# A change to a kernel

A Trainium2 kernel in raw Bass. Each change is traced through the code before it is run; then its result is given, and at the end why.

## The inputs

From the reference program:

~~~python
D_MODEL = 1024
BATCH = 1
SEQ = 128
DEPTH = 2
DEC_BATCH = 1
DEC_SEQ = 128
PAST_LEN = 128
GRID_W = 64
N_HEADS = 16
HEAD_DIM = D_MODEL // N_HEADS
D_DECAY_LORA = 64
D_AAA_LORA = 64
D_GATE_LORA = 128
GN_EPS = 64e-5
RMS_EPS = 1e-6
WIN_H = 8
WIN_W = 16
Q_COLS = 16
K_SPAN = Q_COLS + WIN_W
D_FF = 2816
N_EXPERTS = 8
TOP_K = 2
D_FF_EXPERT = 2816
ATTN_SCALE = HEAD_DIM ** -0.5
kernel_name = 'hybrid_rwkv7_natten_flow_step'
~~~

The reference program's inputs, by name, type and shape:

~~~text
x_prompt: float32 [1, 128, 1024]
x_sample: float32 [1, 128, 1024]
state_l0: float32 [1, 2, 16, 64, 64]
cache_k_l1: float32 [1, 16, 128, 64]
cache_v_l1: float32 [1, 16, 128, 64]
c: float32 [1, 1024]
c_ctx: float32 [1024]
l0_mod_w: float32 [1024, 6144]
l0_mod_b: float32 [6144]
l0_norm_mix_pre: float32 [1024]
l0_norm_mix_post: float32 [1024]
l0_norm_ffn_pre: float32 [1024]
l0_norm_ffn_post: float32 [1024]
l0_mu: float32 [6, 1024]
l0_wr: float32 [1024, 1024]
l0_wk: float32 [1024, 1024]
l0_wv: float32 [1024, 1024]
l0_wo: float32 [1024, 1024]
l0_w0: float32 [2, 1024]
l0_w1: float32 [2, 1024, 64]
l0_w2: float32 [2, 64, 1024]
l0_a0: float32 [2, 1024]
l0_a1: float32 [2, 1024, 64]
l0_a2: float32 [2, 64, 1024]
l0_g1: float32 [1024, 128]
l0_g2: float32 [128, 1024]
l0_k_k: float32 [1024]
l0_k_a: float32 [1024]
l0_r_k: float32 [16, 64]
l0_lnx_w: float32 [1024]
l0_lnx_b: float32 [1024]
l0_ffn_wg: float32 [1024, 2816]
l0_ffn_wu: float32 [1024, 2816]
l0_ffn_wd: float32 [2816, 1024]
l1_mod_w: float32 [1024, 6144]
l1_mod_b: float32 [6144]
l1_norm_mix_pre: float32 [1024]
l1_norm_mix_post: float32 [1024]
l1_norm_ffn_pre: float32 [1024]
l1_norm_ffn_post: float32 [1024]
l1_wqkv: float32 [1024, 3072]
l1_wo: float32 [1024, 1024]
l1_rpb: float32 [16, 15, 31]
l1_router_w: float32 [1024, 8]
l1_router_b: float32 [8]
l1_exp_wg: float32 [8, 1024, 2816]
l1_exp_wu: float32 [8, 1024, 2816]
l1_exp_wd: float32 [8, 2816, 1024]
~~~

## The kernel

This version passes the check below. Parts that the changes do not touch are left out, as marked.

~~~python
from contextlib import ExitStack
import concourse.bass as bass
import numpy as np
from concourse import mybir
F32 = mybir.dt.float32
F32R = mybir.dt.float32r
I32 = mybir.dt.int32
ALU = mybir.AluOpType
ACT = mybir.ActivationFunctionType
AX = mybir.AxisListType.X
P = 128
D = 1024
H = 16
N = D // H
# ... lines 15 to 46 left out
EARLY = 4
# ... lines 48 to 100 left out
        self.eng, self.sem, self.before, self.n, self.lead = eng, sem, 0, 0, 0
# ... lines 102 to 106 left out
        self.before, self.n, self.per = self.before + self.n, 0, per
# ... lines 108 to 117 left out
def build(nc, a):
    with ExitStack() as ctx:
# ... lines 120 to 162 left out
        def mod_block(l, m):
            first = 2 * (MIDDLE if l else EARLY)
# ... lines 165 to 167 left out
            s = slot("late", m - 2 * EARLY) if m >= 2 * EARLY else slot(f"mod{l}", m)
# ... lines 169 to 328 left out
        for name, n in (("mod0", 2 * EARLY), ("mod1", 2 * EARLY), ("ffn", FFN_LOADS), ("late", 2 * (MIDDLE - EARLY)),
# ... lines 330 to 337 left out
        def mod_arrived(eng, l, m):
            late = m - 2 * (MIDDLE if l else EARLY)
            if m < 2 * EARLY:
                arrived(eng, f"mod{l}", m)
            elif late < 0:
                arrived(eng, "late", m - 2 * EARLY)
            else:
                turns = sum((x - late) % LATE == 0 for x in range(MOD_LOADS - 2 * EARLY)) if l else 0
                eng.wait_ge(late_full[late % LATE], 16 * (late // LATE + 1 + turns))
        def mod_bank(l, t):
            if t < EARLY:
# ... lines 349 to 366 left out
        def _(sp):
# ... lines 368 to 383 left out
            for m in range(2 * EARLY):
                load("mod0", m, a["w_mod"][0, m])
            sp.dma_start(LORA, a["w_lora"]).then_inc(lora_full, 16)
            for m in range(2 * EARLY, MOD_LOADS):
                late = m - 2 * EARLY
# ... lines 389 to 408 left out
            for m in range(2 * EARLY):
# ... lines 410 to 417 left out
            for late in range(2 * (MIDDLE - EARLY)):
                sp.wait_ge(lo_ready, UNITS["ffn"] + 2 * (FFN_LOADS - 6 + late))
                load("late", late, a["w_mod"][1, 2 * EARLY + late])
# ... lines 421 to 501 left out
        def _(pe):
# ... lines 503 to 509 left out
            def turn(l, t):
                pe.wait_ge(row_sbuf, MOD_TILES * l + t + 1)
                for f in range(4):
                    j = 4 * t + f
                    if t < EARLY:
                        out = PS[4 * l][:, 2 * j:2 * j + 2]
                    else:
                        j -= 4 * EARLY
                        at = 2 * j + (128 if l == 0 else 0)
                        out = PS[7 if l else 0][:, at:at + 2]
                    last = mm(out, ROW[l][t % 2][:, P * f:P * f + P], con("join"), start=True, stop=True)
                last.then_inc(mod_psum, 1)
            def accumulate(l, t):
                if MOD_TILES * l + t >= 2:
                    pe.wait_ge(row_sbuf, MOD_TILES * l + t - 1)
                out = PS[mod_bank(l, t)]
                for half in range(2):
                    m = 2 * t + half
                    mod_arrived(pe, l, m)
                    w = mod_block(l, m)
                    for k in range(4):
                        last = mm(out[MW * k:MW * k + MW, :], COND[:, 4 * half + k], w[:, 512 * k:512 * k + 512],
                                  start=(half == 0), stop=(half == 1))
                    last.then_inc(mod_used, 1)
            def modulation(l, lo, hi):
                for t in range(lo, hi):
                    accumulate(l, t)
                    if t > lo:
                        turn(l, t - 1)
                turn(l, hi - 1)
# ... lines 540 to 590 left out
            def prep_lora(c, p):
                _, w2 = wblock(p)
                pe.wait_ge(prep_act, 4 * c + 1)
                for n in range(2):
                    for e in range(2):
                        rows = slice(N * e, N * e + N)
                        last = mm(PS[4 + e][:, TT * n:TT * n + TT], w2[rows, n], HID[rows, n],
                                  start=True, stop=True)
                last.then_inc(prep_psum, 1)
            def prep_norm(c):
                pe.wait_ge(prep_pool, 3 * c + 1)
                if not (isinstance(c, int) and c == 0):
                    pe.wait_ge(prep_dve, 6 * (c - 1) + 6)
                mm(PS[6][:, 0:TT], HEADS, SQ, start=True, stop=True).then_inc(prep_psum, 1)
# ... lines 605 to 621 left out
            def gram(e, c, p, k):
# ... lines 623 to 625 left out
                for q in (0, 2, 1, 3):
                    if use and q in (0, 2):
                        pe.wait_ge(gram_sbuf, 2 * use - 1 + q // 2)
                    rows, cs = heads(q)
                    out = PS[2 + q // 2][:, 256 * (q % 2):256 * (q % 2) + 256].rearrange("p (k t) -> p k t", k=2)
                    last = mm(out, (BT if k == 1 else KT)[p][rows, e, cs], AR[p][e][rows, :, cs], start=True, stop=True)
# ... lines 632 to 650 left out
            def right_side(c, p):
# ... lines 652 to 654 left out
                for e in range(2):
                    for q in range(4):
                        rows, _ = heads(q)
                        at = 2 * N * e + N * (q % 2)
                        mm(PS[q // 2][:, at:at + N], GK[p][e][:, q, 0], VN[p][:, q % 2, rows],
                           start=True, stop=(q % 2 == 0))
                    for q in (1, 3):
                        rows, cs = heads(q)
                        at = 2 * N * e + N
                        last = mm(PS[q // 2][:, at:at + N], AR[p][e][rows, 0, cs], S0P[p][rows, e], start=False, stop=True)
# ... lines 665 to 675 left out
                for q in range(4):
                    last = mm(PS[e][then, N * q:N * q + N], GB[p][e][first, q, 0, then], U[e][first, q],
                              start=True, stop=True)
                last.then_inc(chain_psum[e], 1)
            def solve2(e, c, p):
                then = HALVES[1 - e]
                pe.wait_ge(chain_sbuf[e], CH * c + 2)
                for q in range(4):
                    last = mm(PS[e][then, 256 + N * q:256 + N * q + N], TR[p][e][then, q], WU[e][then, q],
                              start=True, stop=True)
                last.then_inc(chain_psum[e], 1)
            def outputs(c, p):
                for e in range(2):
                    pe.wait_ge(chain_sbuf[e], CH * c + 3)
                pe.wait_ge(prep_dve, 6 * c + 6)
                if not (isinstance(c, int) and c == 0):
                    pe.wait_ge(gn_root, c)
                for g in range(G):
                    both = [(q, *heads(q)) for q in (g, 2 + g)]
                    for e in range(2):
                        for q, rows, cs in both:
                            mm(PS[7][rows, cs], VN[p][:, g, rows], GK[p][e][:, q, 1], start=(e == 0), stop=False)
                    if g:
                        for e in range(2):
                            for q, rows, cs in both:
                                mm(PS[7][rows, cs], S0P[p][rows, e], AR[p][e][rows, 1, cs], start=False, stop=False)
                    for e in range(2):
                        for q, rows, cs in both:
                            mm(PS[7][rows, cs], U[e][:, q], GB[p][e][:, q, 1], start=False, stop=(e == 1))
                for e in range(2):
                    both = [(hl, slice(N * hl, N * hl + N)) for hl in range(2)]
                    cols = slice(TT + N * e, TT + N * e + N)
                    for hl, rows in both:
                        mm(PS[7][rows, cols], U[e][:, 2 * hl], HATN[p][:, 2 * e, rows], start=True, stop=False)
                    for hl, rows in both:
                        last = mm(PS[7][rows, cols], VN[p][:, 0, rows], HATN[p][:, 2 * e + 1, rows],
                                  start=False, stop=True)
                last.then_inc(gn_psum, 1)
            def gn_mean(c):
                pe.wait_ge(gn_sbuf, 2 * c + 1)
                mm(PS[7][:, 0:TT], HEADS, YT, start=True, stop=True).then_inc(gn_psum, 1)
            def gn_var(c):
                pe.wait_ge(gn_sbuf, 2 * c + 2)
                mm(PS[7][:, 0:TT], HEADS, YQ, start=True, stop=True).then_inc(gn_psum, 1)
            def mix_step(c, p, prep, ahead, tail):
                if prep is not None:
                    prep_lora(*prep)
                if tail:
                    gn_mean(c - 1)
                for n in range(1, 6):
                    for e in range(2):
                        level_z(e, c, p, n)
                    if prep is not None and n == 1:
                        prep_norm(prep[0])
                    if ahead is not None and n > 1:
                        prep_project(*ahead, (n - 2) // 2, n % 2)
                    if tail and n == 2:
                        gn_var(c - 1)
                    for e in range(2):
                        level_d(e, c, p, n)
                    if ahead is not None and n > 3:
                        prep_project(*ahead, 2, n - 4)
                if ahead is not None:
                    prep_gate(ahead[2])
                right_side(c, p)
                if prep is not None:
                    prep_coef(prep[0])
                for n, f in enumerate((solve0, solve1, solve2)):
                    if prep is not None:
                        gram(n % 2, prep[0], prep[1], 1 + n // 2)
                    for e in range(2):
                        f(e, c, p)
                    if prep is not None and n == 0:
                        prep_hat(prep[0])
                if prep is not None:
                    gram(1, prep[0], prep[1], 2)
                outputs(c, p)
            pe.wait_ge(cond_ready, 2)
            pe.wait_ge(con_in, 16)
            norm_sum(1)
# ... lines 756 to 762 stand in the diff
                pe.wait_ge(mixed_ready, n + 1)
# ... lines 764 to 775 stand in the diff
            modulation(0, 8, MOD_TILES)
            prep_coef(0)
            prep_hat(0)
            pe.wait_ge(mod_ready, 2)
            for k in range(1, 3):
                for e in range(2):
                    gram(e, 0, 0, k)
            mix_step(0, 0, (1, 1), (2, 1, 0), False)
            for i in range(2):
                mix_step(2 * i + 1, 1, (2 * i + 2, 0), (2 * i + 3, i + 1, 1), True)
                mix_step(2 * i + 2, 0, (2 * i + 3, 1), (2 * i + 4, i + 2, 0), True)
            mix_step(5, 1, (6, 0), (7, 3, 1), True)
            mix_step(6, 0, (7, 1), None, True)
            mix_step(7, 1, None, None, True)
            gn_mean(7)
            gn_var(7)
            pe.wait_ge(z_ready, C)
            project_out(0, HT)
            modulation(1, 0, EARLY)
            norm_sum(3)
            def gate_up(phase, base, j, s, n, groups):
                def by(parts):
                    def run(w):
                        for g in range(groups):
                            for k in range(2):
                                for i, x in enumerate(parts):
                                    last = mm(PS[2 * (s % 2) + g], x[:, 2 * n + k, T * g:T * g + T],
                                              w[:, 512 * k:512 * k + 512],
                                              start=(n == 0 and k == 0 and i == 0 and len(parts) == 2),
                                              stop=(n == 3 and k == 1 and len(parts) == 1))
                        return last
                    return run
                if phase == "ffn" and s == 0:
                    pe.wait_ge(xhi_quarter, n + 1)
                    pe.wait_ge(xlo_quarter, n + 1)
                unit(phase, gu_unit(s, n), j, by((XHI, XLO)), by((XHI,)))
            def turn_hidden(base, s, groups):
                pe.wait_ge(hm_ready, base + s + 1)
                for g in range(groups):
                    for f in range(2):
                        at = T * (groups * f + g)
                        last = nc.tensor.transpose(PS[2 * (s % 2)][:, at:at + T], HM[:, g, P * f:P * f + P], IDENT)
                last.then_inc(ht_psum, 1)
            def down(phase, base, j, s, f, groups):
                if f == 0:
                    pe.wait_ge(hhi_ready, base + s + 1)
                    pe.wait_ge(hlo_ready, base + s + 1)
                def by(parts):
                    def run(w):
                        for g in range(groups):
                            for half in range(2):
                                for i, h in enumerate(parts):
                                    last = mm(PS[4 + 2 * g + half], h[:, s % 2, f, T * g:T * g + T],
                                              w[:, 512 * half:512 * half + 512],
                                              start=(s == 0 and f == 0 and i == 0 and len(parts) == 2),
                                              stop=(s == NS - 1 and f == 1 and len(parts) == 1))
                        return last
                    return run
                unit(phase, down_unit(s, f), j, by((HHI, HLO)), by((HHI,)))
            def turn_tokens(j):
                pe.wait_ge(xn_full, 16 * j + 16)
                for c in range(C):
                    last = nc.tensor.transpose(PS[6 + c // 4][:, P * (c % 4):P * (c % 4) + P], XN[:, P * c:P * c + P],
                                               IDENT)
                last.then_inc(xt_psum, 1)
            def swiglu(phase, base, h, groups, j=0):
                if phase == "exp":
                    pe.wait_ge(xhi_ready, h + 1)
                    pe.wait_ge(x_split, h + 1)
                for s in range(NS):
                    for n in range(4):
                        gate_up(phase, base, h, s, n, groups)
                        if n == 1 and s:
                            turn_hidden(base, s - 1, groups)
                    if phase == "exp" and s == 1:
                        pe.wait_ge(down_free, j + 1)
                    for f in range(2):
                        if s:
                            down(phase, base, h, s - 1, f, groups)
                        if s == NS - 1 and f == 0:
# ... lines 856 to 915 left out
            accumulate(1, 4)
            turn_outputs(0)
            accumulate(1, 5)
            turn(1, 4)
            norm_sum(5, B[0])
            turn(1, 5)
# ... lines 922 to 938 left out
            def scores(c, p):
# ... lines 940 to 944 left out
                for hl in range(2):
                    rows = slice(N * hl, N * hl + N)
                    for g in range(G):
                        mm(PS[2 + hl][:, P * g:P * g + P], QK[p][rows, 0, T * g:T * g + T],
                           QK[p][rows, 1, T * g:T * g + T], start=True, stop=True)
                    last = mm(PS[2 + hl][:, 2 * P:3 * P], QK[p][rows, 0, T:2 * T], ctx_k[rows],
                              start=True, stop=True)
                last.then_inc(score_psum, 1)
            def attend(c, p, r):
# ... lines 954 to 968 left out
                for hl in range(2):
                    rows = slice(N * hl, N * hl + N)
                    mm(PS[6][rows, 0:T], VA[p][:, 0, rows], PT[:, hl, 0:P], start=True, stop=True)
                    mm(PS[6][rows, T:2 * T], VA[p][:, 1, rows], PT[:, hl, P:2 * P], start=True, stop=False)
                    last = mm(PS[6][rows, T:2 * T], ctx_v[:, rows], PT[:, hl, 2 * P:3 * P], start=False, stop=True)
# ... lines 974 to 983 left out
            modulation(1, MIDDLE, 10)
# ... lines 985 to 992 left out
                if c % 4 == 3:
                    last.then_inc(hn_psum, 1)
            rw = col("router_w").rearrange("p (c e) -> p c e", c=C)
            for g in range(G):
                for c in range(C):
                    last = mm(PS[4][:, NE * g:NE * g + NE], HT[:, c, T * g:T * g + T], rw[:, c],
                              start=(c == 0), stop=(c == C - 1))
            last.then_inc(logit_psum, 1)
            pe.wait_ge(chosen, 1)
            ch = RT["CH"]
            mm(PS[5][:, 0:NE], SEEN[:, 0, 0], ch[:, 0], start=True, stop=True)
            mm(PS[5][:, NE:2 * NE], ONES, ch[:, 0], start=True, stop=False)
            mm(PS[5][:, NE:2 * NE], SEEN[:, 0, 0], ch[:, 1], start=False, stop=True)
            mm(PS[5][:, 2 * NE:3 * NE], ONES, ch[:, 0], start=True, stop=False)
            mm(PS[5][:, 2 * NE:3 * NE], ONES, ch[:, 1], start=False, stop=True).then_inc(place_psum, 1)
            pe.wait_ge(down_free, 1)
            modulation(1, 10, MOD_TILES)
            pe.wait_ge(mod_ready, 6)
            pe.wait_ge(jobs_ready, 1)
            heavies = pe.value_load(JOBI[0:1, NJ:NJ + 1], min_val=NHEAVY, max_val=NHEAVY + NOVER)
            turn_tokens(0)
            def heavy(h, j):
                swiglu("exp", NS * h + NS, h, 1, j)
            heavy(0, 0)
            with pe.Fori(0, 2) as i:
                light(i, 2 * i + 1)
                heavy(i + 1, 2 * i + 2)
            light(2, 5)
            light(3, 6)
            with pe.Fori(NHEAVY - 1, heavies) as h:
                heavy(h, h + NLIGHT)
            turn_outputs(1)
        @block.scalar
        def _(act):
            order = Order(act, act_order)
            fn = nc.scalar.activation
            act.dma_start(COL, a["cols"]).then_inc(col_in, 16)
            act.dma_start(XT, a["x"]).then_inc(x_in, 16)
            act.dma_start(CON, a["cons"]).then_inc(con_in, 16)
            act.wait_ge(col_in, 16)
            act.wait_ge(cond_ready, 1)
            fn(COND[:, :, 0:G], col("cond").rearrange("p (c g) -> p c g", g=G), ACT.Silu).then_inc(cond_ready, 1)
            def split(phase, u, h=0, j=0):
                at = 2 * FFN_LOADS * h + UNITS[phase] + u
                if u % 2 == 0:
                    arrived(act, phase, u // 2, j)
                if not isinstance(at, int) or at >= NBUF:
                    act.wait_ge(hi_used, at - NBUF + 1)
                    act.wait_ge(lo_ready, at - NBUF + 1)
                fn(HI[:, u % NBUF], raw_unit(phase, u), ACT.Copy).then_inc(hi_ready, 1)
            def rows(l, lo, hi):
                for t in range(lo, hi):
                    act.wait_ge(mod_used, MOD_LOADS * l + 2 * t + 2)
                    if MOD_TILES * l + t >= 2:
                        act.wait_ge(mod_psum, MOD_TILES * l + t - 1)
                    fn(ROW[l][t % 2], PS[mod_bank(l, t)], ACT.Copy).then_inc(row_sbuf, 1)
            def square(b, src, dst=B[1]):
                fn(dst[:, 2 * b:2 * b + 2], src, ACT.Square).then_inc(sq_ready, 1)
            def norm_root(n):
                act.wait_ge(sum_ready, seq(n))
                if n > 1:
                    free, at = {2: (h_ready, 1), 3: (x_ready, 4), 5: (h_quarter, 4), 6: (h_quarter, 8),
                                7: (x_ready, 12)}[n]
                    act.wait_ge(free, at)
                fn(RMS, PS[1][:, 0:TT], ACT.Sqrt, scale=1.0 / D, bias=BIASES[:, 0:1]).then_inc(root_ready, 1)
            def norm(n, src):
                for b in range(4):
                    if src is XT and n > 1:
                        act.wait_ge(x_ready, 4 * (n // 2 - 1) + b + 1)
                    square(b, src[:, 2 * b:2 * b + 2])
                norm_root(n)
            def wo_out(l):
                for b in range(4):
                    act.wait_ge(wo_psum[l], b + 1)
                    bank = PS[2 + b % 2].rearrange("p (c t) -> p c t", c=2)
                    square(b, bank, B[1 + l])
                    fn(B[0][:, 2 * b:2 * b + 2], bank, ACT.Copy).then_inc(wo_sbuf[l], 1)
                norm_root(2 + 4 * l)
            act.wait_ge(x_in, 16)
            for b in range(4):
# ... lines 1073 to 1086 stand in the diff
                if not first:
                    act.wait_ge(prep_pool, 3 * c)
                fn(RKV[:, 0:2], PS[4].rearrange("p (n t) -> p n t", n=2), ACT.Copy)
                act.wait_ge(rkv_psum, 2 * c + 2)
                if not first:
                    act.wait_ge(prep_dve, 6 * c)
                fn(RKV[:, 2], PS[5][:, 0:TT], ACT.Copy)
                gate = GATE[:, c] if isinstance(c, int) else GATE[:, bass.ds(c, 1)].rearrange("p a t -> p (a t)")
                fn(gate, PS[5][:, TT:2 * TT], ACT.Copy).then_inc(prep_act, 1)
            def prep_tanh(c, p):
                act.wait_ge(prep_psum, 4 * c + 1)
                act.wait_ge(prep_dve, 6 * c + 1)
                for e in range(2):
                    fn(THW[:, e], PS[4 + e][:, 0:TT], ACT.Tanh, scale=0.5, bias=PP[p][:, e:e + 1])
                for e in range(2):
                    last = fn(THA[:, e], PS[4 + e][:, TT:2 * TT], ACT.Tanh, scale=0.5,
                              bias=PP[p][:, 2 + e:3 + e])
                order(last)
                order(fn(LD, THW, ACT.Identity, scale=-0.5 * DECAY, bias=BIASES[:, 2:3]))
                order(fn(THW, THA, ACT.Identity, scale=PP[p][:, 5:6], bias=PP[p][:, 6:7]))
                fn(THA, THA, ACT.Identity, scale=-0.5, bias=BIASES[:, 3:4]).then_inc(prep_act, 1)
            def prep_root(c):
                act.wait_ge(prep_dve, 6 * c + 2)
                fn(ROOT, SQ, ACT.Sqrt).then_inc(prep_act, 1)
            def prep_exp(c):
                act.wait_ge(prep_dve, 6 * c + 3)
                fn(PW, CUM, ACT.Exp)
                act.wait_ge(prep_pool, 3 * c + 2)
                fn(PINV, CUM, ACT.Exp, scale=-1.0)
                fn(PX, CUX, ACT.Exp).then_inc(prep_act, 1)
            def right_side(c):
                act.wait_ge(rhs_psum, c + 1)
                for hl in range(2):
                    last = fn(RHSA[:, :, 2 * hl:2 * hl + 2], PS[hl][:, 0:4 * N].rearrange("p (e g i) -> p e g i", e=2, g=2),
                              ACT.Copy)
                last.then_inc(rhs_sbuf, 1)
            def solve0(e, c):
                act.wait_ge(chain_psum[e], CH * c + 1)
                fn(U[e], PS[e][:, 4 * N:8 * N].rearrange("p (q i) -> p q i", q=4), ACT.Copy).then_inc(chain_sbuf[e], 1)
            def solve1(e, c):
                then = HALVES[1 - e]
                act.wait_ge(chain_psum[e], CH * c + 2)
                fn(WU[e][then], PS[e][then, 0:4 * N].rearrange("p (q i) -> p q i", q=4), ACT.Copy)\
                    .then_inc(chain_sbuf[e], 1)
            def outputs(c):
                act.wait_ge(gn_psum, 3 * c + 1)
                if not (isinstance(c, int) and c == 0):
                    act.wait_ge(state_out, 16 * c)
                fn(SFIN, PS[7][:, TT:TT + 2 * N], ACT.Copy).then_inc(state_ready, 1)
                fn(YT, PS[7][:, 0:TT], ACT.Copy).then_inc(gn_sbuf, 1)
                act.wait_ge(state_ready, c + 1)
                dst = a["out_state"][c] if isinstance(c, int) else \
                    a["out_state"][bass.ds(c, 1)].rearrange("a p n -> (a p) n")
                act.dma_start(dst, SFIN).then_inc(state_out, 16)
            def gn_root_(c):
                act.wait_ge(gn_psum, 3 * c + 3)
                if not (isinstance(c, int) and c == 0):
                    act.wait_ge(z_ready, c)
                fn(YR, PS[7][:, 0:TT], ACT.Sqrt, scale=1.0 / N, bias=BIASES[:, 1:2]).then_inc(gn_root, 1)
            def mix_step(c, prep, ahead, tail):
                if prep is not None:
                    prep_tanh(*prep)
                if tail:
                    gn_root_(c - 1)
                if prep is not None:
                    prep_root(prep[0])
                    prep_exp(prep[0])
                right_side(c)
                for f in (solve0, solve1):
                    for e in range(2):
                        f(e, c)
                if ahead is not None:
                    prep_rkv(ahead)
                outputs(c)
            prep_rkv(0)
            prep_tanh(0, 0)
            rows(0, 7, 8)
            prep_root(0)
            prep_exp(0)
            rows(0, 8, MOD_TILES)
            prep_rkv(1)
            mix_step(0, (1, 1), 2, False)
            with act.Fori(0, 2) as i:
                order.enter(i, STEPS_ACT_MIX)
                mix_step(2 * i + 1, (2 * i + 2, 0), 2 * i + 3, True)
                mix_step(2 * i + 2, (2 * i + 3, 1), 2 * i + 4, True)
                order.leave(2)
            mix_step(5, (6, 0), 7, True)
            mix_step(6, (7, 1), None, True)
            mix_step(7, None, None, True)
            gn_root_(7)
            wo_out(0)
            rows(1, 0, EARLY)
            norm(3, XT)
            def swiglu(phase, base, h, groups, j=0, l=0):
                width = T * groups
                def gate(s):
                    act.wait_ge(lo_used, 2 * FFN_LOADS * h + UNITS[phase] + gu_unit(s, 3) + 1)
                    if not (phase == "ffn" and s == 0):
                        act.wait_ge(hm_ready, base + s)
                    if phase == "exp" and s == 0:
                        act.wait_ge(y_free, stored(h, l))
                    for g in range(groups):
                        last = fn(SG[:, g], PS[2 * (s % 2) + g][:, 0:FB], ACT.Silu)
                    last.then_inc(sg_ready, 1)
                def hidden(s):
                    act.wait_ge(ht_psum, base + s + 1)
                    fn(HHI[:, s % 2, :, 0:width], PS[2 * (s % 2)][:, 0:2 * width].rearrange("p (f t) -> p f t", f=2),
                       ACT.Copy).then_inc(hhi_ready, 1)
                for s in range(NS):
                    for n in range(4):
                        if gu_unit(s, n) >= (NBUF if phase == "ffn" else AHEAD):
                            split(phase, gu_unit(s, n), h, j)
                        if n == 0 and s:
                            gate(s - 1)
                    if s:
                        hidden(s - 1)
                        for f in range(2):
                            split(phase, down_unit(s - 1, f), h, j)
                gate(NS - 1)
                split(phase, down_unit(NS - 1, 0), h, j)
                hidden(NS - 1)
                split(phase, down_unit(NS - 1, 1), h, j)
            for u in range(NBUF):
                split("ffn", u)
            for b in range(4):
                act.wait_ge(h_quarter, b + 1)
                fn(XHI[:, 2 * b:2 * b + 2], HT[:, 2 * b:2 * b + 2], ACT.Copy).then_inc(xhi_quarter, 1)
            swiglu("ffn", 0, 0, G)
            act.wait_ge(lo_used, UNITS["exp"])
            for g in range(G):
                for half in range(2):
                    last = fn(flat[0][:, 512 * (2 * g + half):512 * (2 * g + half) + 512], PS[4 + 2 * g + half], ACT.Square, accum_out=NSUM[:, g, half:half + 1])
            last.then_inc(nsum_act, 1)
            act.wait_ge(nsum_dve, 1)
            fn(NROOT, NSUM[:, :, 0], ACT.Sqrt, scale=1.0 / D, bias=BIASES[:, 0:1]).then_inc(nsum_act, 1)
            act.wait_ge(nsum_dve, 2)
            for half in range(2):
                fn(YNAT[:, 0, 512 * half:512 * half + 512], PS[4 + half], ACT.Copy, scale=NROOT[:, 0:1])\
                    .then_inc(yn_act, 1)
            rows(1, 4, 5)
            for b in range(4):
                act.wait_ge(x_ready, 4 + b + 1)
                square(b, XT[:, 2 * b:2 * b + 2], B[0])
            rows(1, 5, 6)
            norm_root(5)
            def attend_in(c, p):
                act.wait_ge(qkv_psum, 2 * c + 1)
                if not isinstance(c, int) or c >= 2:
                    half = (c - p) * 8
                    act.wait_ge(kv_out[p], 2 * half)
                    act.wait_ge(att_psum, c - 1)
                fn(QK[p], PS[0].rearrange("p (n t) -> p n t", n=2), ACT.Copy).then_inc(qkv_sbuf, 1)
                act.wait_ge(qkv_psum, 2 * c + 2)
                fn(VA[p], PS[1][:, 0:TT].rearrange("p (g i) -> p g i", g=G), ACT.Copy).then_inc(qkv_sbuf, 1)
            def attend(c, nxt):
                act.wait_ge(score_ready, 2 * c + 2)
                if not (isinstance(c, int) and c == 0):
                    act.wait_ge(prob_ready, c)
                for hl in range(2):
                    for s, (lo, hi) in enumerate(((0, P), (P, 3 * P))):
# ... lines 1248 to 1268 left out
            rows(1, MIDDLE, 8)
            for b in range(4):
                act.wait_ge(x_ready, 8 + b + 1)
                square(b, XT[:, 2 * b:2 * b + 2])
                if b < 2:
                    rows(1, 8 + b, 9 + b)
# ... lines 1275 to 1281 left out
            rows(1, 10, MOD_TILES)
# ... lines 1283 to 1483 left out
        def _(dve):
# ... lines 1485 to 1554 left out
            gains(1, 0, PS[0], 0, EARLY)
# ... lines 1556 to 1698 left out
            gains(2, 0, PS[0][:, 128:512], EARLY, MOD_TILES)
# ... lines 1700 to 1720 left out
            gains(3, 1, PS[4], 0, EARLY)
# ... lines 1722 to 1773 left out
            gains(4, 1, PS[7], EARLY, MIDDLE)
# ... lines 1775 to 1802 left out
            gains(5, 1, PS[7][:, 8 * (MIDDLE - EARLY):], MIDDLE, 10)
# ... lines 1804 to 1873 left out
            gains(6, 1, PS[7][:, 8 * (10 - EARLY):], 10, MOD_TILES)
# ... lines 1875 to 1995 left out
~~~

## The check

Each version is built for the chip and then run in the instruction-level simulator with its race detector on. The run must end, and the outputs must be finite and agree with the reference within bounds. A version can fail by a data race, a semaphore race, a deadlock, NaN or inf, wrong values, a read of memory that it has not written, or a refusal by the build. The simulator fills memory that was never written with NaN and refuses most reads of bytes that still belong to an earlier tile.

## Change 1, to the kernel above

~~~diff
--- before.py
+++ after.py
@@ -756,7 +756,7 @@
             modulation(0, 0, EARLY)
             pe.wait_ge(root_ready, 1)
             pe.wait_ge(mod_ready, 1)
-            modulation(0, EARLY, EARLY + 2)
+            accumulate(0, EARLY)
             pe.wait_ge(lora_full, 16)
             w1 = LORA.rearrange("p (n k m) -> p n k m", n=3, k=C)
             for n in range(3):
@@ -764,12 +764,16 @@
                 for kc in range(C):
                     last = mm(PS[2 + n][:, 0:TT], w1[:, n, kc], B[n][:, kc], start=(kc == 0), stop=(kc == C - 1))
                 last.then_inc(hid_psum, 1)
-            accumulate(0, 6)
+                if n == 0:
+                    turn(0, EARLY)
+            accumulate(0, EARLY + 1)
             pe.wait_ge(hid_sbuf, 3)
             prep_rkv(0, 0, 0)
             prep_lora(0, 0)
+            turn(0, 5)
+            accumulate(0, 6)
+            prep_norm(0)
             accumulate(0, 7)
-            prep_norm(0)
             turn(0, 6)
             prep_rkv(1, 0, 1)
             turn(0, 7)
@@ -1073,14 +1077,14 @@
                 square(b, XT[:, 2 * b:2 * b + 2])
             act.wait_ge(eps_ready, 1)
             norm_root(1)
-            rows(0, 0, EARLY + 2)
+            rows(0, 0, EARLY + 1)
             act.wait_ge(hid_psum, 1)
             fn(HID[:, 0], PS[2][:, 0:TT], ACT.Tanh).then_inc(hid_sbuf, 1)
             act.wait_ge(hid_psum, 2)
             fn(HID[:, 1], PS[3][:, 0:TT], ACT.Copy).then_inc(hid_sbuf, 1)
             act.wait_ge(hid_psum, 3)
             fn(HID[:, 2], PS[4][:, 0:TT], ACT.Sigmoid).then_inc(hid_sbuf, 1)
-            rows(0, 6, 7)
+            rows(0, 5, 7)
             def prep_rkv(c):
                 first = isinstance(c, int) and c == 0
                 act.wait_ge(rkv_psum, 2 * c + 1)
~~~

### Trace

1. The hunks in order.
 - PE: `modulation(0, EARLY, EARLY + 2)` becomes `accumulate(0, EARLY)`. This touches the tile 4 bank, `mod_used` and `row_sbuf`.
 - PE: `turn(0, EARLY)` enters the lora loop at n == 0. `accumulate(0, 5)` follows the loop in place of `accumulate(0, 6)`.
 - PE: after `prep_lora(0, 0)` come `turn(0, 5)`, `accumulate(0, 6)`, `prep_norm(0)` and `accumulate(0, 7)`.
 - ACT: `rows(0, 0, EARLY + 2)` shrinks to tiles 0 to 4, and `rows(0, 6, 7)` grows to tiles 5 and 6. It still stands after the three HID evacuations. It touches `ROW[0]`, `row_sbuf`, `mod_used` and `mod_psum`.

2. Early part, tiles 0 to 3. `accumulate(0, t)` adds 2 to `mod_used`, one per half, so tiles 0 to 3 give 8. `turn` adds 1 to `mod_psum` per tile, giving 4. ACT `rows` for tile 3 waits `mod_used` 8 and `mod_psum` 2. PE `turn(0, 3)` waits `row_sbuf` 4. Both are met.

3. Tile 4. `accumulate(0, 4)` waits `row_sbuf` >= 3, already met, and brings `mod_used` to 10. ACT tile 4 waits `mod_used` >= 2*4+2 = 10 and `mod_psum` >= 3, then makes `row_sbuf` 5. `turn(0, 4)` waits `row_sbuf` >= 5. The n = 0 lora products before it do not depend on ACT reaching HID in the printed lines. So `mod_psum` becomes 5.

4. Does `turn(0, 4)` between lora groups break an accumulation? With j = 16 - 16 = 0, its output is `PS[0][:, 128:130]`, while the lora groups write `PS[2 + n]`. The n = 0 group ends at `stop=(kc == C - 1)` before the turn. The banks differ and no open group is touched. ACT's HID reads then wait `hid_psum` 1, 2 and 3.

5. Tile 5 accumulation. `accumulate(0, 5)` waits `row_sbuf` >= 4, met, and takes `mod_used` to 12. `mod_bank(0, 5)` is in left-out lines, so whether that bank is still being read cannot be settled here.

6. PE then runs `pe.wait_ge(hid_sbuf, 3)`. ACT performs its three HID evacuations after `hid_psum` 3 without needing any further modulation tile. `hid_sbuf` reaches 3 and PE passes.

7. ACT next enters `rows(0, 5, 7)`. For t = 5, `mod_used` >= 12 and `mod_psum` >= 4 hold, so `row_sbuf` becomes 6. For t = 6 it waits `act.wait_ge(mod_used, MOD_LOADS * l + 2 * t + 2)`, which is 14, and `mod_psum` >= 5, which holds. `mod_used` stands at 12. Who supplies the missing 2? Only PE's `accumulate(0, 6)` is the next source.

8. Can PE reach `accumulate(0, 6)`? Before it stand `prep_rkv(0, 0, 0)`, whose body is left out, and `prep_lora(0, 0)`. The latter opens, past the weight lookup, with `pe.wait_ge(prep_act, 4 * c + 1)`, which is `prep_act` >= 1 for c = 0.

9. Who raises `prep_act` to 1? The printed increments are in ACT's `prep_rkv`, `prep_tanh`, `prep_root` and `prep_exp`, four per c, matching the factor 4. The first is `fn(gate, PS[5][:, TT:2 * TT], ACT.Copy).then_inc(prep_act, 1)` in `prep_rkv`. The `def prep_rkv(c)` text follows `rows(0, 5, 7)`, but a def issues nothing. The call `prep_rkv(0)` comes much later, just before `prep_tanh(0, 0)` and `rows(0, 7, 8)`. It lies behind `rows(0, 5, 7)` on ACT's stream, and the Trainium skill's PSUM page calls the ScalarE queue strict FIFO, so it cannot pass the blocked wait.

10. Cycle: ACT at tile 6 waits `mod_used` 14 from PE's `accumulate(0, 6)`. PE at `prep_lora(0, 0)` waits `prep_act` 1 from ACT's `prep_rkv(0)`. Before the change `accumulate(0, 6)` preceded `prep_lora(0, 0)`, so `rows(0, 6, 7)` could complete; the diff moves it behind.

11. Could another increment free it? The SP loads do not raise `mod_used` in the printed lines. The four printed increments already fill the 4-per-c count of `prep_act`, so an additional hidden one would not fit its waits.

12. Remaining places. `prep_norm(0)` waits `prep_pool` 1 and now stands before `accumulate(0, 7)`, which itself waits `row_sbuf` >= 6, met by tile 5. ACT's later `rows(0, 7, 8)` would need `mod_used` 16, after `prep_tanh`. That part has a forward order, but neither engine arrives there.

13. Ranking. The stall in step 10 is fixed by program order on two streams and holds on every schedule. The unseen bank map of step 5 could hold only a schedule-dependent fault. The forecast is a deadlock between PE at `prep_lora(0, 0)` and ACT at tile 6 of `rows(0, 5, 7)`.

Verdict before the run: it deadlocks (chance of passing: 3 in 100).

### Result

The version deadlocked.

~~~text
DeadlockException: Deadlock detected!
simulate(): machine quiescent with 44 timeline(s) still parked — deadlock:
  core 0 I-12028: parked on SemWait { wait: SyncWait { sync_type: semaphore, id: 165, ant_name: Some("prep_act"), wait_mode: sem_ge_imm, wait_value: Some(1), wait_reg: None }, receive_overhead_ns: 8 }
  core 0 I-12613: parked on SemWait { wait: SyncWait { sync_type: semaphore, id: 164, ant_name: Some("prep_psum"), wait_mode: sem_ge_imm, wait_value: Some(2), wait_reg: None }, receive_overhead_ns: 7 }
  core 0 I-1913: parked on SemWait { wait: SyncWait { sync_type: semaphore, id: 165, ant_name: Some("prep_act"), wait_mode: sem_ge_imm, wait_value: Some(1), wait_reg: None }, receive_overhead_ns: 29 }
[cut]
~~~

## Trying a fix

Steps 7 to 10 found this: `prep_act` (id 165, wanted 1) is where I-12028 and I-1913 park; the cut message prints no engine names. ACT must raise `prep_act` before awaiting tile 6. Shortening `rows(0, 5, 7)` and starting the later `rows` at 6 keeps the new PE order.

~~~diff
--- before.py
+++ after.py
@@ -1085,5 +1085,5 @@
             act.wait_ge(hid_psum, 3)
             fn(HID[:, 2], PS[4][:, 0:TT], ACT.Sigmoid).then_inc(hid_sbuf, 1)
-            rows(0, 5, 7)
+            rows(0, 5, 6)
             def prep_rkv(c):
                 first = isinstance(c, int) and c == 0
@@ -1165,5 +1165,5 @@
             prep_rkv(0)
             prep_tanh(0, 0)
-            rows(0, 7, 8)
+            rows(0, 6, 8)
             prep_root(0)
             prep_exp(0)
~~~

ACT copies tile 5, then `prep_rkv(0)` releases PE. `turn(0, 5)` finds `row_sbuf` 6, and tile 6 gets `mod_used` 14. Tile 7 needs 16, now behind `prep_norm(0)` and `prep_pool` 1; that likely needs nothing after `prep_tanh(0, 0)`. Tile 6 is now read after its later neighbours start: if its unseen bank were `PS[6]`, `prep_norm(0)` would race. Tile order still gives every `ROW` buffer its waits, so passing is likely. Chance of passing: 87 in 100.

The patched version passed the check.

The pass confirms that splitting the ACT copies frees both streams with the new PE order intact; the patched version was not run on a chip. It cures the fault and gives up the tile 6 copy ahead of `prep_rkv(0)` and `prep_tanh(0, 0)`. "ACT must raise `prep_act` before awaiting tile 6" is too strong: PE could instead run `accumulate(0, 6)` before `prep_lora(0, 0)`, untested. The `PS[6]` and `prep_pool` remarks guessed at left-out lines.

## Why change 1 failed

The rule is that two in-order streams stop for good when each holds, behind its own wait, the increment that the other awaits, and nothing else supplies either. It comes from the code, with the strict FIFO on ScalarE from the Trainium skill's PSUM page. Before the change, `accumulate(0, 6)` stood ahead of `prep_lora(0, 0)`, so PE supplied tile 6 without needing ACT's `prep_rkv(0)`. The printed part of the message shows waits for `prep_act` 1 but not ACT's wait for `mod_used` 14; that half of the cycle is read from the code. A chip would hang too; not run.

The trace in hindsight. The forecast was right. Steps 7 to 10 decided it, and their counts 12, 14 and 1 recount correctly. Step 4 understates the footprint: "its output is `PS[0][:, 128:130]`" holds for f = 0 alone; over f = 0 to 3 the turn writes columns 128 to 135. Its bank conclusion stands. Step 13 says the unseen bank map "could hold only a schedule-dependent fault"; that was a guess, as a wrong bank could also fail on every schedule. Steps 5, 8 and 12 rested on left-out lines: the bank map, PE's `prep_rkv` body and what raises `prep_pool`, without which the "forward order" of step 12 was a guess. The patched version keeps the same PE order, so the step 5 doubt gave no failure in the simulator, which settles nothing about the chip.

To carry over. When a producer such as `accumulate(0, 6)` is moved behind a wait on another engine, check that the engine's stream raises that semaphore before it waits for the moved producer's count.
